# A change to a kernel

A Trainium2 kernel in Tile for eight cores. Each change is traced through the code before it is run; then its result is given, and at the end why.

## The inputs

From the reference program:

~~~python
D_MODEL = 1024
BATCH = 1
SEQ = 512
DEPTH = 1
N_META = 16
D_FF = 2816
EPS = 1e-6
FOURIER_GROUPS = 8
FOURIER_GROUP_DIM = 64
D_FOURIER = FOURIER_GROUPS * FOURIER_GROUP_DIM
D_SCONV = 512
SCONV_WIDTH = 3
DN_HEADS = 4
DN_HEAD_DIM = 128
D_DN = DN_HEADS * DN_HEAD_DIM
DN_CONV_WIDTH = 3
CHUNK = 64
N_BRANCH = 3
PROJ_SIZES = (D_FOURIER, 3 * D_SCONV, 3 * D_DN, D_DN, 2 * DN_HEADS, 2 * DN_HEADS, N_BRANCH * D_MODEL)
D_IN_PROJ = D_FOURIER + 3 * D_SCONV + 3 * D_DN + D_DN + 4 * DN_HEADS + N_BRANCH * D_MODEL
kernel_name = "hybrid_fourier_shortconv_gdn_encoder"
_drawn_inputs = setup_float32
def setup_float32(seed: int = 0) -> dict:
    key = jax.random.key(0)
    ks = jax.random.split(key, 20)
    f32 = jnp.float32
    def dense(k, shape, fan_in):
        return jax.random.normal(k, shape, f32) * fan_in ** -0.5
    x = jax.random.normal(ks[0], (BATCH, SEQ, D_MODEL), f32)
    meta_tokens = jax.random.normal(ks[1], (N_META, D_MODEL), f32)
    norm_gains = 1.0 + 0.05 * jax.random.normal(ks[2], (DEPTH, 6, D_MODEL), f32)
    ffn1_wi = dense(ks[3], (DEPTH, D_MODEL, 2 * D_FF), D_MODEL)
    ffn1_wo = dense(ks[4], (DEPTH, D_FF, D_MODEL), D_FF)
    ffn2_wi = dense(ks[5], (DEPTH, D_MODEL, 2 * D_FF), D_MODEL)
    ffn2_wo = dense(ks[6], (DEPTH, D_FF, D_MODEL), D_FF)
    w_in = dense(ks[7], (DEPTH, D_MODEL, D_IN_PROJ), D_MODEL)
    sconv_w = dense(ks[8], (DEPTH, SCONV_WIDTH, D_SCONV), SCONV_WIDTH)
    dn_conv_w = dense(ks[9], (DEPTH, DN_CONV_WIDTH, 3 * D_DN), DN_CONV_WIDTH)
    dn_A_log = jnp.log(jax.random.uniform(ks[10], (DEPTH, 2, DN_HEADS), f32, 1.0, 16.0))
    dt = jnp.exp(jax.random.uniform(ks[11], (DEPTH, 2, DN_HEADS), f32,
                                    math.log(1e-3), math.log(1e-1)))
    dn_dt_bias = dt + jnp.log(-jnp.expm1(-dt))
    dn_norm = 1.0 + 0.05 * jax.random.normal(ks[12], (DEPTH, DN_HEAD_DIM), f32)
    w_fourier = dense(ks[13], (DEPTH, D_FOURIER, D_MODEL), D_FOURIER)
    w_sconv_out = dense(ks[14], (DEPTH, D_SCONV, D_MODEL), D_SCONV)
    w_dn_out = dense(ks[15], (DEPTH, D_DN, D_MODEL), D_DN)
    w_out = dense(ks[16], (DEPTH, D_MODEL, D_MODEL), D_MODEL)
    return {"x": x, "meta_tokens": meta_tokens, "norm_gains": norm_gains,
            "ffn1_wi": ffn1_wi, "ffn1_wo": ffn1_wo, "ffn2_wi": ffn2_wi, "ffn2_wo": ffn2_wo,
            "w_in": w_in, "sconv_w": sconv_w, "dn_conv_w": dn_conv_w, "dn_A_log": dn_A_log,
            "dn_dt_bias": dn_dt_bias, "dn_norm": dn_norm, "w_fourier": w_fourier,
            "w_sconv_out": w_sconv_out, "w_dn_out": w_dn_out, "w_out": w_out}
def setup_float32(seed=0):
    import zlib
    import numpy as np
    out = dict(_drawn_inputs(seed))
    spreads = {}
    factors = {'dn_norm': 3.975}
    for name, (base, spread) in spreads.items():
        noise = np.random.default_rng([zlib.crc32(name.encode()), seed]).standard_normal(out[name].shape)
        drawn = base * np.exp(spread * noise) if base else spread * noise
        out[name] = __import__('jax').numpy.asarray(drawn.astype(out[name].dtype))
    for name, factor in factors.items():
        out[name] = (out[name] * factor).astype(out[name].dtype)
    return out
def setup_inputs():
    return {k: jnp.asarray(v).astype(jnp.bfloat16) for k, v in setup_float32(0).items()}
~~~

## The kernel

This version passes the check below. Parts that the changes do not touch are left out, as marked.

~~~python
import numpy as np
import ml_dtypes
import concourse.bass as bass
from concourse import mybir
from concourse.libnrt import PhysicalAddress, get_dma_mask_from_physical, logical_to_physical_core_id
BF = mybir.dt.bfloat16
F32 = mybir.dt.float32
ALU = mybir.AluOpType
ACT = mybir.ActivationFunctionType
G = [list(range(8))]
EPS = 1e-6
C = 88
# ... lines 13 to 58 left out
def kernel(tc, ins, outs):
# ... lines 60 to 69 left out
    with tc.sbuf_pool(name="w", bufs=1) as wp:
# ... lines 71 to 119 left out
        def load_wi(w, nm, after=None):
# ... lines 121 to 127 left out
        def load_wo(w, nm, after=None):
# ... lines 129 to 160 left out
        def load_cols(o, n, src, after=None):
# ... lines 162 to 257 left out
            with tc.sbuf_pool(name="sf", bufs=2) as sp, tc.collective(replica_groups=G, shared_outs=[t[:] for t in rcp], sems=4) as cc:
                act = sp.tile([128, 3, 2 * H], BF, name="act", bufs=1)
                for m in range(3):
                    M = 128 if m < 2 else 96
                    pa = [ps.tile([128, 512], F32, name="pa", tag="pp") for _ in range(2)]
                    pb = [ps.tile([128, 512], F32, name="pb", tag="pp") for _ in range(2)]
                    for pp, w in ((pa, wa), (pb, wb)):
                        for k in range(8):
                            for hh in range(2):
                                lastmm[0] = nc.tensor.matmul(pp[hh][0:M, 0:H], lhsT=w[:, k, 128 * m:128 * m + M], rhs=H4(k // 4, W)[:, 4 * hh:4 * hh + 4, k % 4, :],
                                                 start=(k == 0), stop=(k == 7))
                        if m == 0 and w is wa:
                            pre()
                    for hh in range(2):
                        sa = sp.tile([128, H], BF, name="sa")
                        ao = act[0:M, m, H * hh:H * hh + H]
                        if rrow is not None:
                            rr = rrow[0:M, 4 * hh:4 * hh + 4, :].rearrange("p s t -> p (s t)")
                            ta = sp.tile([128, H], F32, name="ta")
                            tb = sp.tile([128, H], BF, name="tb")
                            nc.vector.tensor_tensor(out=ta[0:M], in0=pa[hh][0:M, 0:H], in1=rr, op=ALU.mult)
                            act_(out=sa[0:M], in_=ta[0:M], func=ACT.Silu)
                            nc.vector.tensor_tensor(out=tb[0:M], in0=pb[hh][0:M, 0:H], in1=rr, op=ALU.mult)
                            nc.vector.tensor_tensor(out=ao, in0=tb[0:M], in1=sa[0:M], op=ALU.mult)
                        else:
                            act_(out=sa[0:M], in_=pa[hh][0:M, 0:H], func=ACT.Silu)
                            nc.vector.tensor_tensor(out=ao, in0=pb[hh][0:M, 0:H], in1=sa[0:M], op=ALU.mult)
                    if m == 1:
                        mid()
                table(LNEXP)
                for i, d in enumerate(order):
                    e = i // 2
                    py = [ps.tile([128, 512], F32, name="py", tag="pp") for _ in range(2)]
                    for k in range(3):
                        K = 128 if k < 2 else 96
                        for hh in range(2):
                            nc.tensor.matmul(py[hh][:, 0:H], lhsT=wo[0:K, k, 128 * d:128 * (d + 1)], rhs=act[0:K, k, H * hh:H * hh + H],
                                             start=(k == 0), stop=(k == 2))
                    snd = snp[e][:, 0:16 * W].rearrange("p (d s t) -> p d s t", d=2, t=W)
                    for hh in range(2):
                        (nc.vector.tensor_copy if hh else nc.scalar.copy)(out=snd[:, i % 2, 4 * hh:4 * hh + 4, :], in_=py[hh][:, 0:H].rearrange("p (s t) -> p s t", t=W))
                    if i % 2 == 1:
                        inc = cc.remote_dma_broadcast_einops(
                            rcp[e][:, 0:16 * W].rearrange("p (r d t) -> p r d t", d=2, t=W), snd,
                            remote_sem=cc.sems[e], rearrange="R p d S t -> S p R d t")
                for e in range(4):
                    cc.wait_inc(cc.sems[e], inc, acquire=[rcp[e][:]])
                    consume(e)
        def rc4(e, W):
            return rcp[e][:, 0:16 * W].rearrange("p (r d t) -> p r (d t)", d=2, t=W)
        def prep_h(ps, sp, tag, W, gi):
            sq = sp.tile([128, 8, 66], BF, name="sqh")
            nc.scalar.activation(out=sq[:, :, 0:W], in_=h_own[:, :, 0:W], func=ACT.Square)
            pr = ps if tag is None else bank(ps, tag)
            for d in range(8):
                nc.tensor.matmul(pr[:, 0:W], lhsT=ones, rhs=sq[:, d, 0:W], start=(d == 0), stop=(d == 7))
            nc.scalar.copy(out=sh[:, 0:W], in_=pr[:, 0:W])
            nc.gpsimd.tensor_tensor(out=hgp[:, :, 0:W], in0=h_own[:, :, 0:W], in1=gain(gi).unsqueeze(2).to_broadcast([128, 8, W]), op=ALU.mult)
        def norm_pair(ps, sp, piece, tags, W, gi, gn, mul, sq_scale):
            t = sp.tile([128, 8, 66], F32, name="t")
            tg = sp.tile([128, 8, 66], BF, name="tg")
            S = []
            sqs = {}
            def stats(e, after, which=(0, 1, 2)):
                for i in which:
                    for d in range(2):
                        mm = nc.tensor.matmul(S[i][:, 0:W], lhsT=ones, rhs=sqs[e][:, i, d, 0:W], start=(e == 0 and d == 0), stop=(e == 3 and d == 1))
                        nosync(mm.ins, after)
                        S_last[0] = mm.ins.name
            S_last, dots = [None], []
            def step(e):
                if not S:
                    S.extend(tg_ if not isinstance(tg_, str) else bank(ps, tg_) for tg_ in tags)
                y, last = piece(e)
                te = t[:, 2 * e:2 * e + 2, 0:W]
                sq = sp.tile([128, 3, 2, 66], BF, name="sq", bufs=3)
                sqs[e] = sq
                nc.scalar.activation(out=sq[:, 0, :, 0:W], in_=y, func=ACT.Square)
                ot = nc.vector.scalar_tensor_tensor(out=te, in0=y, scalar=mul, in1=gain(gi)[:, 2 * e:2 * e + 2].unsqueeze(2).to_broadcast([128, 2, W]), op0=ALU.mult, op1=ALU.mult)
                ox = nc.vector.tensor_tensor(out=sq[:, 1, :, 0:W], in0=te, in1=h_own[:, 2 * e:2 * e + 2, 0:W], op=ALU.mult)
# ... lines 338 to 344 stand in the diff
                    if e == 3:
                        for o_ in dots:
                            nosync(o_.ins, ot.ins.name)
                        prev = last.ins.name
                        for i in (0, 2, 1):
                            for e_ in (1, 2, 3):
                                stats(e_, prev, (i,))
                                prev = S_last[0]
                    return
                if e > 0:
                    stats(e - 1, last.ins.name)
                if e == 3:
                    stats(3, last.ins.name)
            def finish(pw):
                warm(pw, 11, after=S_last[0])
                r = sp.tile([128, 66], F32, name="r")
                rb = sp.tile([128, 66], BF, name="rb")
                a = sp.tile([128, 66], F32, name="a")
                r2 = sp.tile([128, 66], F32, name="r2")
                r2b = sp.tile([128, 66], BF, name="r2b")
                r_, a_, r2_ = r[:, 0:W], a[:, 0:W], r2[:, 0:W]
                act_(out=r2_, in_=S[0][:, 0:W], func=ACT.Ln, scale=sq_scale / 1024, bias=epsc[:])
                act_(out=r_, in_=r2_, func=ACT.Exp, scale=-0.5)
                a2 = sp.tile([128, 66], F32, name="a2")
                a2_ = a2[:, 0:W]
                act_(out=a2_, in_=r2_, func=ACT.Exp, scale=-1.0)
                act_(out=rb[:, 0:W], in_=r2_, func=ACT.Exp, scale=-0.5)
                nc.vector.scalar_tensor_tensor(out=a_, in0=S[1][:, 0:W], scalar=2.0, in1=r_, op0=ALU.mult, op1=ALU.mult)
                nc.vector.tensor_tensor(out=a2_, in0=S[2][:, 0:W], in1=a2_, op=ALU.mult)
                nc.vector.tensor_tensor(out=a_, in0=a_, in1=sh[:, 0:W], op=ALU.add)
                nc.vector.tensor_tensor(out=a_, in0=a_, in1=a2_, op=ALU.add)
                la = nc.vector.tensor_scalar(out=a_, in0=a_, scalar1=0.0, scalar2=None, op0=ALU.max)
                act_(out=a_, in_=a_, func=ACT.Ln, scale=1.0 / 1024, bias=epsc[:])
                act_(out=r2b[:, 0:W], in_=a_, func=ACT.Exp, scale=-0.5)
                u = sp.tile([128, 8, 66], BF, name="u", tag="sqh")
                for i in range(2):
                    q = slice(4 * i, 4 * i + 4)
                    u1 = nc.vector.tensor_tensor(out=u[:, q, 0:W], in0=tg[:, q, 0:W], in1=rb[:, 0:W].unsqueeze(1).to_broadcast([128, 4, W]), op=ALU.mult)
                    nosync(u1.ins, la.ins.name)
                    nc.vector.tensor_tensor(out=u[:, q, 0:W], in0=u[:, q, 0:W], in1=hgp[:, q, 0:W], op=ALU.add)
                for i in range(2):
                    q = slice(4 * i, 4 * i + 4)
                    hl = nc.vector.tensor_tensor(out=hnp[i][:, 0:4 * W].rearrange("p (d t) -> p d t", t=W), in0=u[:, q, 0:W], in1=r2b[:, 0:W].unsqueeze(1).to_broadcast([128, 4, W]), op=ALU.mult)
                for i in range(2):
                    lw_ = warm(pw, 7, rhs=hnp[i][:, 0:4 * W], after=lw_ if i else None)
                with tc.collective(replica_groups=G, shared_outs=[t_[:] for t_ in hgt], sems=2) as cc:
                    for i in range(2):
                        inc = cc.remote_dma_broadcast_einops(hgt[i][:, 0:32 * W].rearrange("p (r f) -> p r f", r=8), hnp[i][:, 0:4 * W], remote_sem=cc.sems[i], repeat="R p f -> S p R f")
                    for i in range(2):
                        cc.wait_inc(cc.sems[i], inc, acquire=[hgt[i][:]])
                lt = nc.vector.tensor_tensor(out=t[:, :, 0:W], in0=t[:, :, 0:W], in1=r_.unsqueeze(1).to_broadcast([128, 8, W]), op=ALU.mult)
                nosync(lt.ins, hl.ins.name)
                nc.vector.tensor_tensor(out=h_own[:, :, 0:W], in0=h_own[:, :, 0:W], in1=t[:, :, 0:W], op=ALU.add)
            return step, finish
        dg = wp.tile([128, 12, 128], BF, name="dg")
        ff, fb = pc[:, 0:1], pc[:, 1:2]
        sn1 = tc.sbuf_pool(name="sn1", bufs=1)
        sp1 = sn1.__enter__()
        def mid1():
            pt2 = px1.tile([128, 16], BF, name="pt2", tag="x0")
            nc.tensor.transpose(pt2[:], stg2[:], ident[0:16, 0:16])
            nc.vector.tensor_copy(gc2[:], pt2[:])
            po = px1.tile([128, 8, 66], BF, name="po", tag="x1")
            for d in range(8):
                nc.tensor.transpose(po[:, d, :], xown[:, 128 * d:128 * (d + 1)], ident[0:66, 0:66])
            nc.vector.tensor_copy(h_own[:], po[:])
            prep_h(px1, sp1, "x0", 66, 2)
        def piece1(e):
            p = px1.tile([128, 512], F32, name="py1", tag=f"x{e}") if e < 2 else ps.tile([128, 512], F32, name="py1", tag="pp")
            for R in range(8):
                mm = nc.tensor.matmul(p[:, 0:132], lhsT=ident, rhs=rc4(e, 66)[:, R, :], start=(R == 0), stop=(R == 7))
            lastp[e] = mm
            return p[:, 0:132].rearrange("p (d t) -> p d t", d=2), mm
        S1 = []
        step1, finish1 = norm_pair(None, sp1, piece1, S1, 66, 1, 2, 0.5, 1.0)
        def consume1(e):
            if e == 0:
                S1.extend(ps.tile([128, 512], F32, name="S", tag="pp") for _ in range(3))
            step1(e)
            if e == 3:
# ... lines 425 to 1004 left out
            m2 = sp.tile([128, 8, 64], BF, name="m2", tag="ETb")
            pFS = [[pptile() for c_ in range(2)] for u in range(2)]
            pDs = [bank(ps, f"r{u}") for u in range(2)]
            def m4(ap):
                return ap[:, 0:256].rearrange("p (d t) -> p d t", t=64)
            ybs, ops = [], {}
            for u in range(2):
                q_ = slice(4 * u, 4 * u + 4)
                for c_ in range(2):
                    for d in range(4 * u, 4 * u + 4):
                        for P in range(4):
                            mm_(m4(pFS[u][c_])[:, d % 4, :], lhsT=wfs[:, 4 * c_ + P, 128 * d:128 * d + 128], rhs=fs_[:, P, c_, :], start=(P == 0), stop=(P == 3))
                if u == 0:
                    with tc.high_priority(2000):
                        pr_ = bank(ps, "s0")
                        for h_ in range(4):
                            mm_(pr_[:, 64 * h_:64 * h_ + 64], lhsT=rob[:, h_:h_ + 1].to_broadcast([64, 128]), rhs=ident[0:64, 0:64], start=True, stop=True)
                        og = sp.tile([128, 4, 64], BF, name="og")
                        oo = nc.vector.tensor_tensor(out=og[:], in0=od[:], in1=pr_[:, 0:256].rearrange("p (h t) -> p h t", t=64), op=ALU.mult)
                        nosync(oo.ins, fso.ins.name)
                for o_, c_ in ((m1, 0), (m2, 1)):
                    yb = sp.tile([128, 256], BF, name="yb", bufs=4)
                    ybs.append(nc.scalar.copy(out=yb[:], in_=pFS[u][c_][:, 0:256]))
                    ops[u, c_] = nc.vector.tensor_tensor(out=o_[:, q_], in0=m4(yb), in1=gar[c_][:, q_], op=ALU.mult)
                ops[u, 2] = nc.vector.tensor_tensor(out=m1[:, q_], in0=m1[:, q_], in1=m2[:, q_], op=ALU.add)
            for u in range(2):
                q_ = slice(4 * u, 4 * u + 4)
                for d in range(4 * u, 4 * u + 4):
                    for h_ in range(4):
                        mm_(m4(pDs[u])[:, d % 4, :], lhsT=wdn[:, h_, 128 * d:128 * d + 128], rhs=og[:, h_, :], start=(h_ == 0), stop=(h_ == 3))
                m3 = sp.tile([128, 4, 64], BF, name="m3", bufs=2)
                ops[u, 3] = nc.vector.tensor_tensor(out=m3[:], in0=m4(pDs[u]), in1=gar[2][:, q_], op=ALU.mult)
                ops[u, 4] = nc.vector.tensor_tensor(out=mg[:, q_], in0=m1[:, q_], in1=m3[:], op=ALU.add)
            prev = None
            for key in ((0, 0), (0, 1), (0, 2), (1, 0), (0, 3), (0, 4), (1, 1), (1, 2), (1, 3), (1, 4)):
                if prev is not None:
                    nosync(ops[key].ins, prev.ins.name)
                prev = ops[key]
            nosync(table(LNEXP).ins, ybs[-1].ins.name)
            pMs = [pptile(), pptile(), bank(ps, "s0"), bank(ps, "s1")]
            last = []
            for u in range(2):
                for e in range(4):
                    for d in range(2):
                        for k_ in range(4 * u, 4 * u + 4):
                            m = mm_(pMs[e][:, 64 * d:64 * d + 64], lhsT=wout[:, k_, 256 * e + 128 * d:256 * e + 128 * d + 128], rhs=mg[:, k_, :], start=(k_ == 0 and d == 0), stop=(k_ == 7 and d == 1))
                    last.append(m)
            def pieceM(e):
                return pMs[e][:, 0:128].rearrange("p (d t) -> p d t", d=2), last[4 + e]
            stepM, finishM = norm_pair(ps, sp, pieceM, [pptile(), pptile(), bank(ps, "r0")], 64, 3, 4, 1.0, 1.0)
            for e in range(4):
                stepM(e)
            finishM(pptile())
        table(SILU)
        with tc.sbuf_pool(name="sn2", bufs=1) as sp:
            hT = sp.tile([128, 512], F32, name="hT")
            fr = [sp.tile([128, 8, 256], BF, name=f"fr{i}") for i in range(4)]
            p2s = tc.psum_pool(name="psf2", bufs=6)
            ps = p2s.__enter__()
            ps2_ = tc.psum_pool(name="psx2", bufs=1)
            px2 = ps2_.__enter__()
            hc = sp.tile([128, 4, 2, 64], BF, name="hc")
            def mid2():
                hco = nc.gpsimd.tensor_copy(hc[:], h_own[:, :, 0:64].rearrange("p (u e) t -> p e u t", u=2))
                for i, t_ in enumerate(fr):
                    nosync(nc.gpsimd.memset(t_[64 * (i % 2):64 * (i % 2) + 64], 0.0).ins, hco.ins.name)
            ss = sp.tile([128, 4], F32, name="ss")
            s2 = sp.tile([128, 2], F32, name="s2")
            tt = sp.tile([128, 512], F32, name="tt")
            lastT = [None]
            def consume2(e):
                pT = px2.tile([128, 512], F32, name="pT", tag=f"x{e % 2}")
                for R in range(8):
                    lastT[0] = nc.tensor.matmul(pT[:, 0:128], lhsT=rc4(e, 64)[:, R, :], rhs=ident, start=(R == 0), stop=(R == 7))
                if e == 0:
                    phT = ps.tile([128, 512], F32, name="phT", tag="pp")
                    for e_ in range(4):
                        mm = nc.tensor.matmul(phT[:, 128 * e_:128 * e_ + 128], lhsT=hc[:, e_].rearrange("p u t -> p (u t)"), rhs=ident, start=True, stop=True)
                        nosync(mm.ins, lastT[0].ins.name)
                        lastT[0] = mm
# ... lines 1085 to 1091 stand in the diff
            if True:
                pss = ps.tile([128, 512], F32, name="pss", tag="pp")
                for i, s_ in enumerate((s2[:, 1:2], ss[:, 3:4])):
                    mm = nc.tensor.matmul(pss[:, 0:1], lhsT=pm[:, 0:128], rhs=s_, start=(i == 0), stop=(i == 1))
                    nosync(mm.ins, lastT[0].ins.name)
                r = sp.tile([128, 1], F32, name="rf")
                act_(out=r[:], in_=pss[:, 0:1], func=ACT.Ln, scale=1.0 / 1024, bias=epsc[:])
                act_(out=r[:], in_=r[:], func=ACT.Exp, scale=-0.5)
                fs = [sp.tile([128, 256], BF, name=f"fs{i}") for i in range(2)]
                for i in range(2):
                    c_ = slice(256 * i, 256 * i + 256)
                    nc.vector.scalar_tensor_tensor(out=fs[i][:], in0=tt[:, c_], scalar=r[:, 0:1], in1=hT[:, c_], op0=ALU.mult, op1=ALU.add)
                ov = outs[0][0].rearrange("(r p) d -> p r d", p=64)
                with tc.collective(replica_groups=G, shared_outs=[t_[:] for t_ in fr], sems=4) as cc:
                    for arm in tc.SwitchCoreId([mybir.EngineType.Pool], n=256):
                        rank, node = arm.logical % 8, arm.node_id_4
                        phys = [logical_to_physical_core_id(arm.logical - rank + r_, node, trn_type="TRN2") for r_ in range(8)]
                        masks = [get_dma_mask_from_physical(p_, phys[0]) for p_ in phys]
                        dst = PhysicalAddress.from_phys(phys[0])
                        for i in range(4):
                            p_ = slice(64 * (i % 2), 64 * (i % 2) + 64)
                            cc.remote_dma(fr[i][p_, rank, :], fs[i // 2][p_], remote_sem=cc.sems[i], pid=dst.pnc, routing_id=dst.rid, dma_engine_mask=masks[rank])
                        if rank == 0:
                            for i in range(4):
                                cc.wait_inc(cc.sems[i], sum(bin(m_).count("1") for m_ in masks), acquire=[fr[i][:]])
                for i in range(4):
                    hf = i % 2
                    o_ = 512 * hf + 256 * (i // 2)
                    (nc.scalar if hf else nc.sync).dma_start(out=ov[:, :, o_:o_ + 256], in_=fr[i][64 * hf:64 * hf + 64])
            ps2_.__exit__(None, None, None)
            p2s.__exit__(None, None, None)
~~~

## The check

Each version is built for the chip and then run in the instruction-level simulator with its race detector on. The run must end, and the outputs must be finite and agree with the reference within bounds. A version can fail by a data race, a semaphore race, a deadlock, NaN or inf, wrong values, a read of memory that it has not written, or a refusal by the build. The simulator fills memory that was never written with NaN and refuses most reads of bytes that still belong to an earlier tile. Tile gives a tile its slot at its first write; tiles of one tag take their slots in the order in which the code first writes them, while other ready work may be reordered; a deadlock over slots is found when the kernel is built. The race detector takes semaphore waits and drains, with what follows from them, as order. Queue order serves between TensorE's matmuls and transposes, except in the row-tile case below; on another engine it does not order a compute instruction's write after an earlier compute instruction's read, whatever the distance. It also counts as data races, when nothing orders them, two engines on one PSUM bank and 32-partition quadrant, reads included; two matmuls from different row tiles of one tiling mode into one bank and quadrant; and two Pool instructions in which different Q7 cores both read or both write the same 16 partitions, the cores being counted from each operand's start partition. A wait on an engine's compute instruction covers its earlier compute instructions. Most reads of SBUF or PSUM bytes last written under another tensor's name are refused, padding included.

## Change 1, to the kernel above

~~~diff
--- before.py
+++ after.py
@@ -338,7 +338,7 @@
                 nc.scalar.activation(out=sq[:, 2, :, 0:W], in_=te, func=ACT.Square)
                 nc.gpsimd.tensor_tensor(out=tg[:, 2 * e:2 * e + 2, 0:W], in0=te, in1=gain(gn)[:, 2 * e:2 * e + 2].unsqueeze(2).to_broadcast([128, 2, W]), op=ALU.mult)
                 if gi == 3:
-                    if e in (1, 2):
+                    if e == 2:
                         dots.append(ox)
                     if e == 1:
                         stats(0, last.ins.name)
@@ -1085,7 +1085,7 @@
                     nc.vector.tensor_copy(hT[:], phT[:])
                 jk = sp.tile([128, 128], BF, name="jk", bufs=2)
                 nc.scalar.activation(out=jk[:], in_=pT[:, 0:128], func=ACT.Square, accum_out=ss[:, e:e + 1])
-                if e in (1, 2):
+                if e == 2:
                     nc.gpsimd.tensor_tensor(out=s2[:, e - 1:e], in0=ss[:, 0:1] if e == 1 else s2[:, 0:1], in1=ss[:, e:e + 1], op=ALU.add)
                 nc.vector.scalar_tensor_tensor(out=tt[:, 128 * e:128 * e + 128], in0=pT[:, 0:128], scalar=0.5, in1=g5[:, e, :], op0=ALU.mult, op1=ALU.mult)
             ffn(ps, w2a, w2b, w2o, 64, None, [0, 4, 1, 5, 2, 6, 3, 7], lambda: None, mid2, consume2)
~~~

### Trace

1. Hunk 1, in `norm_pair.step`: `if e in (1, 2): dots.append(ox)` becomes `if e == 2:`. It touches the list `dots`, which is used only for `nosync` edges at `e == 3` when `gi == 3`. Hunk 2, in `consume2`: the guard of the Pool add into `s2[:, e - 1:e]` becomes `e == 2`. It touches `s2` ([128, 2] F32, pool "sn2", bufs=1, columns 0 and 1) and `ss` ([128, 4] F32).

2. Hunk 1, facts. With `gi == 3` (the `stepM` call), `ox` at e=1 and e=2 were both appended, and at e=3 the loop `for o_ in dots: nosync(o_.ins, ot.ins.name)` ran over both. Now only the `ox` of e=2 gets that edge. Its definition is in the left-out lines, but the uses `nosync(u1.ins, la.ins.name)` and `nosync(mm.ins, after)` show the first argument placed after the second.

3. Question: does the lost edge carry a data dependency? `ox` of e=1 writes `sq[:, 1, :, 0:W]` from `te` and `h_own`; the matmuls in `stats(1, ...)` read `sqs[1][:, 1, d, 0:W]`. That read-after-write is on a tile, and Tile tracks it and makes the semaphore. The removed edge only allows `ox` of e=1 earlier on VectorE.

4. Question: can the freer order close a cycle over slots? `sq` has `bufs=3` and four tiles at e=0..3. The tile of e=3 takes the slot of e=0, first written by the Square activation at e=3, which needs the release by `stats(0, last.ins.name)`, issued at e=1. The edge dropped only removes a constraint, and `stats(1)` comes after `last` of e=3 as before. A graph with one edge fewer gains no cycle from that edge; hunk 1 changes order only.

5. Hunk 2, first trips. e=0: activation writes `ss[:, 0:1]` by `accum_out`; no Pool add in either version. e=1: activation writes `ss[:, 1:2]`; formerly the Pool add wrote `s2[:, 0:1] = ss[:, 0:1] + ss[:, 1:2]`, through the arm `ss[:, 0:1] if e == 1`. Now no instruction is issued there.

6. e=2: the Pool add is issued with `out=s2[:, 1:2]`, `in0=s2[:, 0:1]` (the conditional picks the else arm, since e is not 1), `in1=ss[:, 2:3]`. e=3: no add; `ss[:, 3:4]` stays for the matmul.

7. Question: who writes `s2[:, 0:1]` before this read? `s2 = sp.tile([128, 2], F32, name="s2")` is followed by no memset. Its name inside this scope is used in the Pool add and in `(s2[:, 1:2], ss[:, 3:4])` only. The sole writer of column 0 was the e=1 add. `mid2` sets `hc` and `fr`, not `s2`. The rest of the pool's scope is printed up to its end, so no left-out line lies between allocation and use.

8. Consequence: at e=2 GpSimd reads 4 bytes per partition at column 0 that no instruction wrote under the name `s2`. A tile gets its slot at its first write, which is now this same add's output to column 1; so the read of column 0 is of a tile with no earlier write at all. SBUF in that slot either was never written (NaN) or holds bytes last written by an earlier pool's tile, since the pools with `sp` before "sn2" have closed.

9. Question: does it show as a refused read or as NaN? Bytes left from another tensor's name are refused at the read; bytes never written are NaN. "sn2" follows the large mixer pools and reuses stack space, so earlier bytes are likely there, and a read with no writer may also be caught as such. In each case the read of unwritten memory comes first.

10. Question: would the build stop it instead? The read of a tile with no writer could be refused when the tile is traced or scheduled, but no printed line shows such a check; the operand itself is legal: [128, 1] F32 in SBUF on GpSimd. Races: the surviving add reads `ss[:, 2:3]` from ScalarE, tracked by Tile. If the values were finite, the sum would still lack `ss[:, 0:1]` and `ss[:, 1:2]`.

11. Weighing: hunk 1 removes an ordering edge and looks harmless. Hunk 2 removes the only writer of `s2[:, 0:1]` while the e=2 add still reads it, on every schedule. The forecast is a failure at that read, as a read of memory not written under its name, with NaN and wrong values behind it.

Verdict before the run: it reads memory that it has not written, or goes out of bounds (chance of passing: 2 in 100).

### Result

The version read memory that it had not written, or went out of bounds.

~~~text
concourse.bass_interp.WorkerFailure: Worker process crashed during simulation: 1 (exit code 1), 3 (exit code 1), 4 (exit code 1), 5 (exit code 1), 6 (exit code 1), 7 (exit code 1), 8 (exit code 1)
Worker 1 raised RuntimeError: Attempt to read data for sbuf tensor s2_2031 (id: 262) accessed memory that's potentially conflicting with
- a_697 (line 362, id: 86)
- AT_984 (line 667, id: 125)
~~~

## Trying a fix

Step 7 found it. The message's `s2_2031` is the read of `s2[:, 0:1]` at e=2; `a_697` (line 362, `finish`'s `a`) and `AT_984` (line 667, left out) are stale owners. The repair must supply the first sum; computing it under `if e == 2:` keeps the changed guard.

~~~diff
--- before.py
+++ after.py
@@ -1087,5 +1087,6 @@
                 nc.scalar.activation(out=jk[:], in_=pT[:, 0:128], func=ACT.Square, accum_out=ss[:, e:e + 1])
                 if e == 2:
-                    nc.gpsimd.tensor_tensor(out=s2[:, e - 1:e], in0=ss[:, 0:1] if e == 1 else s2[:, 0:1], in1=ss[:, e:e + 1], op=ALU.add)
+                    nc.gpsimd.tensor_tensor(out=s2[:, 0:1], in0=ss[:, 0:1], in1=ss[:, 1:2], op=ALU.add)
+                    nc.gpsimd.tensor_tensor(out=s2[:, 1:2], in0=s2[:, 0:1], in1=ss[:, 2:3], op=ALU.add)
                 nc.vector.scalar_tensor_tensor(out=tt[:, 128 * e:128 * e + 128], in0=pT[:, 0:128], scalar=0.5, in1=g5[:, e, :], op0=ALU.mult, op1=ALU.mult)
             ffn(ps, w2a, w2b, w2o, 64, None, [0, 4, 1, 5, 2, 6, 3, 7], lambda: None, mid2, consume2)
~~~

Column 0 is now written before it is read, from columns of `ss` already filled by e=2, so `pss` again sums all four squares. Both Pool adds use the same partitions per core, and Tile tracks the dependency. No tile or space is added. The remaining risk is the freer order of hunk 1, whose data dependencies Tile still tracks; a fault there could have been hidden, but none is visible. Chance of passing: 94 in 100.

The patched version passed the check.

The patch cures the fault: column 0 gets its sum before the second add reads it, and the check passes; the patched version was not run on a chip. The guard `if e == 2:` stays. The first add is not dropped: it now stands in the trip e=2 instead of the trip e=1. Hunk 1 passed along with the patch. Restoring `if e in (1, 2):` in `consume2` would also give column 0 its writer, but it would take back hunk 2.

## Why change 1 failed

The rule that decides the case is the check's own: most reads of bytes last written under another tensor's name are refused, and the Pool add's read of `s2[:, 0:1]` is one of them. Before the change, the Pool add of e=1 protected these lines, because it wrote `s2[:, 0:1]` before the add of e=2 read it. Hunk 2 drops that add and keeps the read.

A chip would be harmed by the code's own arithmetic: the sum of squares would hold stale bytes in place of the first two terms, and `r`, then `fs` and the output, follow from it (not run).

The trace in hindsight. The forecast was right, by the right cause; steps 6 to 8 decided it and hold.

Step 9 left open whether earlier bytes or NaN would be met; the message settles it, naming earlier tiles. Step 10's doubt about a refusal by the build is settled too: the program reached simulation. Steps 2 to 4 rested in part on the left-out definition of `nosync`; the patched version keeps hunk 1's edit and passes, which agrees with their reading that the edit is harmless under this check.

To carry over. When a change keeps an instruction from being issued, check that every remaining read of the bytes it wrote still has an earlier writer. An accumulation whose first trip seeds the buffer through a conditional operand is one such case.
